# Move the first two weight-block sums of each FFN layer from the Vector engine to GPSIMD

A Trainium2 kernel in raw Bass, reviewed for correctness before it was run.

## The reference

~~~python
import math
import jax, jax.numpy as jnp
from jax import lax
import numpy as np
D_MODEL = 1024
BATCH = 1
SEQ = 512
DEPTH = 4
DEC_BATCH = 8
DEC_SEQ = 1
PAST_LEN = 256
PAGE_SIZE = 128
N_MIXERS = 3
POOL_WINDOWS = (2, 4, 8, 16)
N_POOL_GROUPS = len(POOL_WINDOWS)
POOL_GROUP = D_MODEL // N_POOL_GROUPS
POOL_HIST = max(POOL_WINDOWS) - 1
CONV_WIDTH = 31
CONV_HIST = CONV_WIDTH - 1
N_HEADS = 8
HEAD_DIM = D_MODEL // N_HEADS
QK_DIM = HEAD_DIM // 2
D_FF = -(-8 * D_MODEL // (3 * 256)) * 256
QBLOCK = 128
NORM_EPS = 1e-6
MASK_VALUE = -1e30
N_POOL_LAYERS = len(range(0, DEPTH, N_MIXERS))
N_CONV_LAYERS = len(range(1, DEPTH, N_MIXERS))
N_ATTN_LAYERS = len(range(2, DEPTH, N_MIXERS))
kernel_name = "pool_conv_diffattn_hybrid_step"
def rmsnorm(x, g):
    xf = x.astype(jnp.float32)
    y = xf * lax.rsqrt(jnp.mean(xf * xf, axis=-1, keepdims=True) + NORM_EPS)
    return (y * g.astype(jnp.float32)).astype(x.dtype)
def layernorm(x, g, b):
    xf = x.astype(jnp.float32)
    mu = jnp.mean(xf, axis=-1, keepdims=True)
    xc = xf - mu
    y = xc * lax.rsqrt(jnp.mean(xc * xc, axis=-1, keepdims=True) + NORM_EPS)
    return (y * g.astype(jnp.float32) + b.astype(jnp.float32)).astype(x.dtype)
def alibi_slopes():
    return jnp.exp2(-8.0 * jnp.arange(1, N_HEADS + 1, dtype=jnp.float32) / N_HEADS)
def pool_mix(u, n_hist, w, scale):
    B, L, D = u.shape
    T = L - n_hist
    uf = u.astype(jnp.float32)
    cs = jnp.concatenate([jnp.zeros((B, 1, D), jnp.float32), jnp.cumsum(uf, axis=1)], axis=1)
    hi = np.arange(n_hist + 1, L + 1)
    diffs = []
    for g, win in enumerate(POOL_WINDOWS):
        lo = np.maximum(hi - win, 0)
        cnt = (hi - lo).astype(np.float32)
        sl = slice(g * POOL_GROUP, (g + 1) * POOL_GROUP)
        mean = (cs[:, hi, sl] - cs[:, lo, sl]) / cnt[None, :, None]
        diffs.append(mean - uf[:, n_hist:, sl])
    d = jnp.stack(diffs, axis=2)
    y = jnp.einsum('btgc,gcd->btgd', d, w.astype(jnp.float32)).reshape(B, T, D)
    return (y * scale.astype(jnp.float32)).astype(u.dtype)
def conv_module(h, hist, w_in, b_in, dw, dw_b, ln_g, ln_b, w_out, b_out):
    a = h @ w_in + b_in
    glu = a[..., :D_MODEL] * jax.nn.sigmoid(a[..., D_MODEL:])
    full = jnp.concatenate([hist, glu], axis=1)
    c = lax.conv_general_dilated(full, dw[:, None, :], window_strides=(1,), padding='VALID',
                                 dimension_numbers=('NWC', 'WIO', 'NWC'),
                                 feature_group_count=D_MODEL) + dw_b
    c = jax.nn.silu(layernorm(c, ln_g, ln_b))
    y = c @ w_out + b_out
    return y, full[:, -CONV_HIST:]
def swiglu(h, w_gate, w_up, w_down):
    return (jax.nn.silu(h @ w_gate) * (h @ w_up)) @ w_down
def diff_project(h, w_qkv, q_norm, k_norm):
    B, T, _ = h.shape
    q, k, v = jnp.split(h @ w_qkv, 3, axis=-1)
    q = rmsnorm(q.reshape(B, T, N_HEADS, 2, QK_DIM), q_norm)
    k = rmsnorm(k.reshape(B, T, N_HEADS, 2, QK_DIM), k_norm)
    v = v.reshape(B, T, N_HEADS, HEAD_DIM)
    return q, k, v
def diff_core(q, k, v, q_pos, k_pos, lam):
    s = jnp.einsum('bqhcd,bkhcd->bhcqk', q, k).astype(jnp.float32) * (QK_DIM ** -0.5)
    dist = (q_pos[:, None] - k_pos[None, :]).astype(jnp.float32)
    s = s - alibi_slopes()[None, :, None, None, None] * dist
    s = jnp.where(dist >= 0, s, MASK_VALUE)
    p = jax.nn.softmax(s, axis=-1)
    a = p[:, :, 0] - lam * p[:, :, 1]
    return jnp.einsum('bhqk,bkhd->bqhd', a.astype(v.dtype), v)
def diff_output(o, subln, w_o, lambda_init):
    B, T = o.shape[:2]
    o = rmsnorm(o, subln) * (1.0 - lambda_init)
    return o.reshape(B, T, D_MODEL) @ w_o
def setup_inputs(seed: int = 0) -> dict:
    key = jax.random.key(seed)
    ks = iter(jax.random.split(key, 40))
    f32 = jnp.float32
    def nrm(shape, scale):
        return jax.random.normal(next(ks), shape, f32) * scale
    n_pages = PAST_LEN // PAGE_SIZE
    n_used = DEC_BATCH * n_pages
    n_phys = n_used + n_used // 4
    perm = jax.random.permutation(next(ks), n_phys)
    page_table = perm[:n_used].reshape(DEC_BATCH, n_pages).astype(jnp.int32)
    return {
        "x_prompt": nrm((BATCH, SEQ, D_MODEL), 1.0),
        "x_sample": nrm((DEC_BATCH, DEC_SEQ, D_MODEL), 1.0),
        "state_pool": nrm((N_POOL_LAYERS, DEC_BATCH, POOL_HIST, D_MODEL), 1.0),
        "state_conv": nrm((N_CONV_LAYERS, DEC_BATCH, CONV_HIST, D_MODEL), 0.5),
        "cache_k": nrm((N_ATTN_LAYERS, n_phys, PAGE_SIZE, N_HEADS, 2, QK_DIM), 1.0),
        "cache_v": nrm((N_ATTN_LAYERS, n_phys, PAGE_SIZE, N_HEADS, HEAD_DIM), 1.0),
        "page_table": page_table,
        "norm_mix": 1.0 + nrm((DEPTH, D_MODEL), 0.05),
        "norm_ffn": 1.0 + nrm((DEPTH, D_MODEL), 0.05),
        "pool_w": nrm((N_POOL_LAYERS, N_POOL_GROUPS, POOL_GROUP, POOL_GROUP), POOL_GROUP ** -0.5),
        "pool_scale": 1.0 + nrm((N_POOL_LAYERS, D_MODEL), 0.1),
        "conv_w_in": nrm((N_CONV_LAYERS, D_MODEL, 2 * D_MODEL), D_MODEL ** -0.5),
        "conv_b_in": nrm((N_CONV_LAYERS, 2 * D_MODEL), 0.01),
        "conv_dw": nrm((N_CONV_LAYERS, CONV_WIDTH, D_MODEL), CONV_WIDTH ** -0.5),
        "conv_dw_b": nrm((N_CONV_LAYERS, D_MODEL), 0.01),
        "conv_ln_g": 1.0 + nrm((N_CONV_LAYERS, D_MODEL), 0.05),
        "conv_ln_b": nrm((N_CONV_LAYERS, D_MODEL), 0.01),
        "conv_w_out": nrm((N_CONV_LAYERS, D_MODEL, D_MODEL), D_MODEL ** -0.5),
        "conv_b_out": nrm((N_CONV_LAYERS, D_MODEL), 0.01),
        "attn_w_qkv": nrm((N_ATTN_LAYERS, D_MODEL, 3 * D_MODEL), D_MODEL ** -0.5),
        "attn_q_norm": 1.0 + nrm((N_ATTN_LAYERS, QK_DIM), 0.05),
        "attn_k_norm": 1.0 + nrm((N_ATTN_LAYERS, QK_DIM), 0.05),
        "attn_lq1": nrm((N_ATTN_LAYERS, QK_DIM), 0.1),
        "attn_lk1": nrm((N_ATTN_LAYERS, QK_DIM), 0.1),
        "attn_lq2": nrm((N_ATTN_LAYERS, QK_DIM), 0.1),
        "attn_lk2": nrm((N_ATTN_LAYERS, QK_DIM), 0.1),
        "attn_subln": 1.0 + nrm((N_ATTN_LAYERS, HEAD_DIM), 0.05),
        "attn_w_o": nrm((N_ATTN_LAYERS, D_MODEL, D_MODEL), D_MODEL ** -0.5),
        "ffn_w_gate": nrm((DEPTH, D_MODEL, D_FF), D_MODEL ** -0.5),
        "ffn_w_up": nrm((DEPTH, D_MODEL, D_FF), D_MODEL ** -0.5),
        "ffn_w_down": nrm((DEPTH, D_FF, D_MODEL), D_FF ** -0.5),
    }
def reference(x_prompt, x_sample, state_pool, state_conv, cache_k, cache_v, page_table,
              norm_mix, norm_ffn, pool_w, pool_scale,
              conv_w_in, conv_b_in, conv_dw, conv_dw_b, conv_ln_g, conv_ln_b, conv_w_out, conv_b_out,
              attn_w_qkv, attn_q_norm, attn_k_norm, attn_lq1, attn_lk1, attn_lq2, attn_lk2,
              attn_subln, attn_w_o, ffn_w_gate, ffn_w_up, ffn_w_down):
    xp, xs = x_prompt, x_sample
    Bp, Tp, _ = xp.shape
    Bs, Ts, _ = xs.shape
    past = page_table.shape[1] * PAGE_SIZE
    pool_p, pool_s, conv_p, conv_s = [], [], [], []
    kp_rows, vp_rows, ks_rows, vs_rows = [], [], [], []
    ia = ib = ic = 0
    for i in range(DEPTH):
        kind = i % N_MIXERS
        hp = rmsnorm(xp, norm_mix[i])
        hs = rmsnorm(xs, norm_mix[i])
        if kind == 0:
            yp = pool_mix(hp, 0, pool_w[ia], pool_scale[ia])
            full_s = jnp.concatenate([state_pool[ia], hs], axis=1)
            ys = pool_mix(full_s, POOL_HIST, pool_w[ia], pool_scale[ia])
            pool_p.append(hp[:, -POOL_HIST:])
            pool_s.append(full_s[:, -POOL_HIST:])
            ia += 1
        elif kind == 1:
            cargs = (conv_w_in[ib], conv_b_in[ib], conv_dw[ib], conv_dw_b[ib],
                     conv_ln_g[ib], conv_ln_b[ib], conv_w_out[ib], conv_b_out[ib])
            yp, hist_p = conv_module(hp, jnp.zeros((Bp, CONV_HIST, D_MODEL), hp.dtype), *cargs)
            ys, hist_s = conv_module(hs, state_conv[ib], *cargs)
            conv_p.append(hist_p)
            conv_s.append(hist_s)
            ib += 1
        else:
            lambda_init = 0.8 - 0.6 * math.exp(-0.3 * i)
            lam = (jnp.exp(jnp.sum(attn_lq1[ic].astype(jnp.float32) * attn_lk1[ic].astype(jnp.float32)))
                   - jnp.exp(jnp.sum(attn_lq2[ic].astype(jnp.float32) * attn_lk2[ic].astype(jnp.float32)))
                   + lambda_init)
            q, k, v = diff_project(hp, attn_w_qkv[ic], attn_q_norm[ic], attn_k_norm[ic])
            nb = Tp // QBLOCK
            qb = q.reshape(Bp, nb, QBLOCK, N_HEADS, 2, QK_DIM).transpose(1, 0, 2, 3, 4, 5)
            posb = jnp.arange(Tp).reshape(nb, QBLOCK)
            kpos = jnp.arange(Tp)
            ob = lax.map(lambda a: diff_core(a[0], k, v, a[1], kpos, lam), (qb, posb))
            o = ob.transpose(1, 0, 2, 3, 4).reshape(Bp, Tp, N_HEADS, HEAD_DIM)
            yp = diff_output(o, attn_subln[ic], attn_w_o[ic], lambda_init)
            kp_rows.append(k)
            vp_rows.append(v)
            qn, kn, vn = diff_project(hs, attn_w_qkv[ic], attn_q_norm[ic], attn_k_norm[ic])
            k_past = cache_k[ic][page_table].reshape(Bs, past, N_HEADS, 2, QK_DIM)
            v_past = cache_v[ic][page_table].reshape(Bs, past, N_HEADS, HEAD_DIM)
            k_all = jnp.concatenate([k_past, kn.astype(k_past.dtype)], axis=1)
            v_all = jnp.concatenate([v_past, vn.astype(v_past.dtype)], axis=1)
            os_ = diff_core(qn, k_all, v_all, past + jnp.arange(Ts), jnp.arange(past + Ts), lam)
            ys = diff_output(os_, attn_subln[ic], attn_w_o[ic], lambda_init)
            ks_rows.append(kn)
            vs_rows.append(vn)
            ic += 1
        xp = xp + yp
        xs = xs + ys
        xp = xp + swiglu(rmsnorm(xp, norm_ffn[i]), ffn_w_gate[i], ffn_w_up[i], ffn_w_down[i])
        xs = xs + swiglu(rmsnorm(xs, norm_ffn[i]), ffn_w_gate[i], ffn_w_up[i], ffn_w_down[i])
    return (xp, xs, jnp.stack(pool_p), jnp.stack(pool_s), jnp.stack(conv_p), jnp.stack(conv_s),
            jnp.stack(kp_rows), jnp.stack(vp_rows), jnp.stack(ks_rows), jnp.stack(vs_rows))
_drawn_inputs = setup_inputs
def setup_inputs(seed=0):
    import zlib
    import numpy as np
    out = dict(_drawn_inputs(seed))
    spreads = {}
    factors = {'conv_b_in': 5.381,
     'conv_dw_b': 5.619,
     'conv_ln_b': 8.0,
     'conv_b_out': 6.76,
     'attn_q_norm': 3.366,
     'attn_lq1': 4.852,
     'attn_lk1': 200.0,
     'attn_lq2': 61.032,
     'attn_lk2': 64.0,
     'attn_subln': 3.813}
    for name, (base, spread) in spreads.items():
        noise = np.random.default_rng([zlib.crc32(name.encode()), seed]).standard_normal(out[name].shape)
        drawn = base * np.exp(spread * noise) if base else spread * noise
        out[name] = __import__('jax').numpy.asarray(drawn.astype(out[name].dtype))
    for name, factor in factors.items():
        out[name] = (out[name] * factor).astype(out[name].dtype)
    return out
~~~

## The kernel before

This version passed the check below.

Parts that the change does not touch are left out, as marked.

~~~python
import math
from contextlib import ExitStack
import numpy as np
import concourse.bass as bass
from concourse import mybir
F32 = mybir.dt.float32
F32R = mybir.dt.float32r
I32 = mybir.dt.int32
ALU = mybir.AluOpType
ACT = mybir.ActivationFunctionType
AX = mybir.AxisListType
P = 128
D = 1024
KT = D // P
SEQ, DEC = 512, 8
T = SEQ + DEC
HALF = T // 2
FF = 2816
FT = FF // P
HEADS, QK = 8, 64
PAST, PAGE = 256, 128
WINDOWS = (2, 4, 8, 16)
HIST_P, HIST_C, TAPS = 15, 30, 31
EPS = 1e-6
LAMBDA_INIT = 0.8 - 0.6 * math.exp(-0.3 * 2)
SCALE = QK ** -0.5
TAIL_P = HIST_P + DEC
TAIL_C = HIST_C + DEC
FH = 11
PLAIN = 4
PAIRS_OF = (range(0, FH - PLAIN), range(FH - PLAIN, 2 * FH - PLAIN))
PAIRS = 2 * FH - PLAIN
LOADS, DOWN, DOWN_M = [], [], []
# ... lines 34 to 41 left out
FFN_UNITS, FFN_TILES = _u, _m
UNIT_LOAD = {at_[1]: l for l, at_ in enumerate(LOADS) if at_[0] == "unit"}
PAIR_LOAD = {at_[1]: l for l, at_ in enumerate(LOADS) if at_[0] == "pair" and at_[2] == 0}
ORDER = [("pool0", 2, 8), ("ffn0", FFN_UNITS, FFN_TILES), ("conv_in", 16, 16), ("conv_out", 8, 8),
         ("ffn1", FFN_UNITS, FFN_TILES), ("qkv", 24, 24), ("w_o", 8, 8),
         ("ffn2", FFN_UNITS, FFN_TILES), ("pool1", 2, 8), ("ffn3", FFN_UNITS, FFN_TILES)]
UNIT, TILE = {}, {}
# ... lines 49 to 52 left out
UNITS = _u
V_MIX, V_FFN, V_PSCALE, V_BIN, V_DWB, V_LNG, V_LNB, V_BOUT, V_DW, V_QN, V_KN, V_SUB = (
    0, 32, 64, 80, 96, 104, 112, 120, 128, 376, 377, 378)
C_ID, C_BLK, C_DIST, C_POS, C_SEL, C_HALF, C_DIAG = 0, 128, 256, 768, 1024, 1056, 1058
N_CONST = C_DIAG + 32
BAND = P + max(WINDOWS)
B_MAIN, B_EDGE, B_HIST, B_SMP, B_OWN = 0, 4 * BAND, 4 * BAND + 64, 4 * BAND + 96, 4 * BAND + 104
N_BAND = B_OWN + KT
SS, ROOT, RSTD = 0, 5, 10
def sample_row(b, h=0):
    return 32 * (b % 4) + HEADS * (b // 4) + h
KEY_BANKS = DEC * HEADS // 2
TURN_BANK = (0, 1, 2, 0, 1, 2, 3, 1)
def key_takes(n):
    return n // 3 + 1 if n % 3 == 2 else 2 * (n // 3) + n % 3 + 1
class At:
# ... lines 69 to 73 left out
    def v(self):
        return self.start if self.i is None else self.i * self.step + self.start
    def slot(self, depth):
        assert self.step % depth == 0
        return self.start % depth
    def turn(self, depth):
        assert self.step % depth == 0
        return At(self.start // depth, self.step // depth, self.i)
def raw_of(n):
# ... lines 83 to 87 left out
    return n + off
def raw_of_pair(layer, j):
    return At(UNIT[f"ffn{layer}"] + (len(LOADS) - FFN_UNITS) * layer + PAIR_LOAD[j])
def at(start, step, i):
    return At(start + step * i) if isinstance(i, int) else At(start, step, i)
# ... lines 93 to 96 left out
XIN = {1: 0, 2: 1, 3: 2, 4: 3, 5: 4, 7: 5}
PIECES = (((0, 0), (P, 1)), ((0, 2),), ((0, 3),))
MIX = {"pool0": 0, "conv": 9, "attn": 17, "pool1": 26}
VEC_LOADS = (8, 7)
DVE_TILES, POOL_TILES, PE_TILES = (1, 3), (0, 2), (4, 5, 6, 7)
SHIFTS, ROUNDS = 4, 8
ZW = SEQ + SHIFTS * (ROUNDS - 1)
TAPS_IN_LOOP = (0, 4, 10, 17, 23, 30, 46, 62)
PRODUCTS_IN_LOOP = (4, 12, 20, 28, 36, 44, 56, 62)
BY_SP = 8
DIAGONALS_AT = (1, 6, 11, 20)
STORED = {"pool0": 2, "conv": 4, "attn": 4 + 2 * HEADS, "pool1": 6 + 2 * HEADS, "end": 4 + 2 * HEADS + 2 * KT}
# ... lines 109 to 135 left out
def trunk_step(nc, x_prompt, x_sample, state_pool, state_conv, cache_k, cache_v, page_table,
# ... lines 137 to 143 left out
    with ctx:
# ... lines 145 to 165 left out
        sq = fixed("sq", [P, 2, T])
        raw = fixed("raw", [P, 4, 1024])
        w_hi = [fixed(f"w_hi{s}", [P, 1024], F32R) for s in range(2)]
        w_lo = [fixed(f"w_lo{s}", [P, 1024], F32R) for s in range(2)]
# ... lines 170 to 213 left out
        take = overlay(stage_at)
        w_sum = take("w_sum", [P, 4, 512])
        begun = [take(f"begun{n}", [P, HALF]) for n in range(3)]
        with_t1 = take("with_t1", [P, HALF])
# ... lines 218 to 251 left out
        POOL_IN = ((x_rows, xs_rows, hist_rows, band_c, stage), (x_turned, xs_l, hist_l, band_l, rows_l))
# ... lines 253 to 307 left out
        R = P
# ... lines 309 to 324 left out
        k_place = v_page[0:2] + in_xin[0:2] + in_mix
        w_o_slot = raw_of(At(UNIT["w_o"])).slot(4)
        assert w_o_slot <= 2
        in_raw = raw[:, w_o_slot:w_o_slot + 2, :]
        v_place = [in_xin[2], v_page[0], v_page[1], v_page[2], in_raw, v_page[3], in_xin[0], in_xin[1]]
        y_sb = nc.alloc_sbuf_tensor_at("y_sb", [P, KT, SEQ + P], F32, offset=xin_at)
        acc = nc.alloc_psum_tensor("acc", [P, 4, 512], F32)
        pair = nc.alloc_psum_tensor("pair", [P, 2, 512], F32)
        bank6 = nc.alloc_psum_tensor("bank6", [P, 512], F32)
        bank7 = nc.alloc_psum_tensor("bank7", [P, 512], F32)
        bank = [bank6, bank7]
        def sem(name):
            return ctx.enter_context(nc.semaphore(name))
        landed = [sem(f"landed{s}") for s in range(4)]
        split_hi, split_lo = sem("split_hi"), sem("split_lo")
        units_done = sem("units_done")
# ... lines 341 to 385 left out
        block = ctx.enter_context(nc.Block())
        blk_hi, blk_lo, blk_done = sem("blk_hi"), sem("blk_lo"), sem("blk_done")
        w_summed, x_scaled, x_summed = sem("w_summed"), sem("x_scaled"), sem("x_summed")
        xs_hi_ok, xs_lo_ok = sem("xs_hi_ok"), sem("xs_lo_ok")
        begun_ok, joined, new_scaled = sem("begun_ok"), sem("joined"), sem("new_scaled")
        XS = ((xn0, xn0_hi, xn0_lo, slice(0, 4)), (xn0, xn0_hi, xn0_lo, slice(4, 8)), (xt, xt_hi, xt_lo, 1),
              (xt, xt_hi, xt_lo, 0), (xt, xt_hi, xt_lo, 2))
        XS = [(own[:, k], hi[:, k], lo[:, k]) for own, hi, lo, k in XS]
        XS += [(xn1[:, 4:8], late_hi[:, 1], late_lo[:, 1]), (xt3[:], late_hi[:, 0], late_lo[:, 0])]
        X_SUMMED = (0, 0, 2, 1, 4, 0, 3)
        X_READ = (1, 3, 3, 2, 4, 0, 3)
        BLOCK_W = [(t[:, 0, :], t[:, 1, :]) for t in (block0, block1, block2)]
        BLOCK_W += [(w_hi[b // 2][:, b % 2 * 512:b % 2 * 512 + 512], w_lo[b // 2][:, b % 2 * 512:b % 2 * 512 + 512]) for b in range(4)]
        EARLY_W = [(t[:, 0, :], t[:, 1, :]) for t in early]
        W_SUM = (None, None, 1, 0, 2, 3, None)
# ... lines 401 to 404 left out
        def block_of(b, q):
            if b < 2:
                return raw[:, q.slot(4), 512 * b:512 * b + 512]
            if b == 6:
                return raw[:, (q + 1).slot(4), 512:1024]
            return w_sum[:, W_SUM[b], :]
        def smp_bank(q):
            return acc[:, 1, :] if q else bank7[:]
# ... lines 413 to 419 left out
        TP = {"start": 0, "conv": 12, "pool1": 18, "end": 34}
        @block.sync
        def _(sp):
            def into_raw(slot, src, cols):
                sp.dma_start(raw[:, slot, 0:cols].rearrange("p (k c) -> p k c", c=src.shape[-1]), src).then_inc(landed[slot], 16)
            def load(n, src, cols=1024):
                if n.start >= 4:
                    sp.wait_ge(split_lo, n.start - 3)
                into_raw(raw_of(n).slot(4), src, cols)
            def tiles(w, k0, k1, col):
                return w[k0 * P:k1 * P, col].rearrange("(k p) c -> p k c", p=P)
# ... lines 431 to 433 left out
            def load_ffn(layer):
                base = UNIT[f"ffn{layer}"]
                base_load = raw_of(At(base)).start
                def gate_up(g, f):
# ... lines 438 to 441 left out
                for l, (kind, n, g) in enumerate(LOADS):
# ... lines 443 to 446 left out
                    else:
                        sp.wait_ge(blk_lo, 7 * (PAIRS * layer + n4 + 1))
                    if kind == "pair":
                        src = gate_up(g, PLAIN + n)
# ... lines 451 to 530 left out
            load_ffn(2)
            sp.wait_ge(blk_done, 7 * 3 * PAIRS)
            sp.dma_start(band_l[:], shape_constants[:, N_CONST:N_CONST + N_BAND]).then_inc(bands_in, 16)
            sp.dma_start(hist_l[:], state_pool[1].rearrange("b j d -> (b j) d")).then_inc(hist_in, 16)
# ... lines 535 to 546 left out
        def _(pe):
            def half_products(m, h, w_tile, s, k_hi, k_lo, start, stop):
                b = 2 * m.slot(2) + h
                for t, (w, v) in enumerate(((w_hi[s], k_hi), (w_hi[s], k_lo), (w_lo[s], k_hi))):
                    last = pe.matmul(acc[:, b, 0:HALF], w[:, w_tile * P:(w_tile + 1) * P],
# ... lines 552 to 558 left out
            def unit(n, m, hi, lo, k0=0, k1=KT, kn_=KT, before=None):
# ... lines 560 to 562 left out
                for k in range(k0, k1):
                    if before is not None:
                        before(k)
                    last = tile_products(m, k - k0, n.slot(2), hi[:, k, :], lo[:, k, :], k == 0, k == kn_ - 1)
                last.then_inc(units_done, 1)
            def means(r):
# ... lines 569 to 602 left out
            def pool(q):
# ... lines 604 to 622 left out
                def group(g):
# ... lines 624 to 626 left out
                    for mt in range(2):
# ... lines 628 to 632 left out
                        for k in range(2):
                            last = tile_products(m, ((g % 2) * 2 + k) * 2 + mt, n.slot(2),
                                                 mix_hi[:, 2 * g + k, :], mix_lo[:, 2 * g + k, :], k == 0, k == 1)
                        last.then_inc(units_done if (g % 2, mt) == (1, 1) else tile_done, 1)
# ... lines 637 to 705 left out
            def ffn(layer):
                u, m0, r = UNIT[f"ffn{layer}"], TILE[f"ffn{layer}"], 2 * layer + 1
                first_unit(At(u), At(m0), r, XIN[r])
                for j in range(1, 2 * PLAIN):
                    unit(At(u + j), At(m0 + j), xin_hi, xin_lo)
                def block(J, b):
                    pe.wait_ge(blk_lo, 7 * J + b + 1)
                    pe.wait_ge(xs_lo_ok, 7 * layer + b + 1)
                    hi, lo = block_w(J - PAIRS * layer, b)
                    _, x_hi, x_lo = XS[b]
                    for k in range(4):
# ... lines 717 to 721 left out
                def seven_blocks(j, tiles_done):
                    J = PAIRS * layer + j
# ... lines 724 to 782 left out
            def conv_mixer():
# ... lines 784 to 844 left out
                for k in range(KT + 2):
                    for i, t in ((0, k), (1, k - 2)):
                        if 0 <= t < KT:
# ... lines 848 to 857 left out
                            else:
                                last = tile_products(At(m0 + i), t, At(u + i).slot(2), mix_hi[:, t, :], mix_lo[:, t, :], t == 0, t == KT - 1)
                            if t == KT - 1:
                                last.then_inc(units_done, 1)
                for i in range(2, KT):
                    unit(At(u + i), At(m0 + i), mix_hi, mix_lo)
            def attention():
# ... lines 865 to 1052 left out
                def half_unit(i, h):
                    n, m = At(UNIT["w_o"] + i), At(TILE["w_o"] + i)
                    for k in range(KT):
# ... lines 1056 to 1058 left out
                        if (i, h) == (0, 0) and k >= 6:
                            pe.wait_ge(mix_lo_ok, MIX["attn"] + k + 1)
                        last = half_products(m, h, k, n.slot(2), mix_hi[:, k, :], mix_lo[:, k, :], k == 0, k == KT - 1)
                    return last
                pe.wait_ge(split_lo, UNIT["w_o"] + 2)
# ... lines 1064 to 1080 left out
            pool(0)
            ffn(0)
            conv_mixer()
            ffn(1)
            attention()
            ffn(2)
            pool(1)
            ffn(3)
        @block.scalar
        def _(act):
# ... lines 1091 to 1095 left out
            def split(n, cols=1024):
                q = raw_of(n)
                act.wait_ge(landed[q.slot(4)], (q.turn(4).v + 1) * 16)
                if n.start >= 2:
                    act.wait_ge(units_done, (n + -1).v)
                act.activation(w_hi[n.slot(2)][:, 0:cols], raw[:, q.slot(4), 0:cols], ACT.Copy).then_inc(split_hi, 1)
            def squares(r, m, c):
                if r > 1 or m.start >= 2:
# ... lines 1104 to 1198 left out
            def take_tile(n, k, src):
                take_batch(n, x[:, k, 0:SEQ], src)
            def ffn(layer):
                u, m0, r = UNIT[f"ffn{layer}"], TILE[f"ffn{layer}"], 2 * layer + 1
                token_scale(r)
                if layer == 0:
# ... lines 1205 to 1216 left out
                def high(j, b):
                    q, J = raw_of_pair(layer, j), PAIRS * layer + j
                    if b < 2:
                        act.wait_ge(landed[q.slot(4)], (q.turn(4).v + 1) * 16)
                    elif b == 6:
                        act.wait_ge(landed[(q + 1).slot(4)], ((q + 1).turn(4).v + 1) * 16)
                    else:
                        act.wait_ge(w_summed, 4 * J + (3, 1, 2, 4)[b - 2])
                    act.activation(block_w(j, b)[0], block_of(b, q), ACT.Copy).then_inc(blk_hi, 1)
                def h_high(f):
                    act.wait_ge(h_ready, FT * layer + f + 1)
                    act.activation(h_hi[:, f % FH, :], h2[:], ACT.Copy).then_inc(h_hi_ok, 1)
                def copy_begun(J, b):
                    act.wait_ge(blk_done, 7 * J + b + 1)
                    if J:
                        act.wait_ge(joined, 4 * J - 3 + b // 2)
                    if J == PAIRS * layer and b == 0:
                        act.wait_ge(sg_ready, FT * layer + PLAIN)
                    act.activation(begun[b // 2][:], pair[:, J % 2, 0:HALF], ACT.Copy).then_inc(begun_ok, 1)
                for c in range(PLAIN):
# ... lines 1237 to 1249 left out
                    else:
# ... lines 1251 to 1254 left out
                        x_high(5)
                        copy_begun(PAIRS * layer, 0)
                        high(0, 5)
                        x_high(6)
# ... lines 1259 to 1265 left out
                def join(j, ahead, last):
                    J, f = PAIRS * layer + j, PLAIN + j
                    for b in range(7):
                        if b == 6:
# ... lines 1270 to 1547 left out
            pool(0)
            ffn(0)
            conv_mixer()
            ffn(1)
            attention()
            ffn(2)
            pool(1)
            ffn(3)
        @block.vector
        def _(dve):
# ... lines 1558 to 1562 left out
            def split(n, cols=1024):
                dve.wait_ge(split_hi, (n + 1).v)
                if n.start >= 2:
                    dve.wait_ge(units_done, (n + -1).v)
                dve.tensor_tensor(w_lo[n.slot(2)][:, 0:cols], raw[:, raw_of(n).slot(4), 0:cols],
                                  w_hi[n.slot(2)][:, 0:cols].bitcast(F32), ALU.subtract).then_inc(split_lo, 1)
            def accumulator(m):
                b = 2 * m.slot(2)
                return acc[:, b:b + 2, 0:HALF]
            def next_low(xi, m, gain):
                dve.wait_ge(xin_hi_ok, m.v + (8 * xi + 1))
                g = vec[:, gain + m.start:gain + m.start + 1] if m.i is None else vec[:, bass.ds((m + gain).v, 1)]
                dve.scalar_tensor_tensor(tile_of(xin_lo, m), tile_of(x, m), g, tile_of(xin_hi, m).bitcast(F32),
                                         ALU.mult, ALU.subtract).then_inc(xin_lo_ok, 1)
            def pool(q):
                u, m0, mix = UNIT[f"pool{q}"], TILE[f"pool{q}"], MIX[f"pool{q}"]
                gain = V_MIX + 24 * q
                band = POOL_IN[q][3]
                def low(m):
                    dve.wait_ge(mix_hi_ok, mix + m + 1 + (m > 1))
                    dve.scalar_tensor_tensor(mix_lo[:, m, 0:SEQ], pair[:, m % 2, :], vec[:, gain + m:gain + m + 1],
                                             mix_hi[:, m, 0:SEQ].bitcast(F32), ALU.mult, ALU.subtract).then_inc(mix_lo_ok, 1)
                def update(m):
                    if m % 4 == 3:
# ... lines 1587 to 1639 left out
                dve.wait_ge(mix_hi_ok, mix + 3)
                dve.tensor_tensor(mix_lo[:, :, SEQ:T], smp_diff[:], mix_hi[:, :, SEQ:T].bitcast(F32), ALU.subtract)\
                   .then_inc(mix_lo_ok, 1)
                low(2)
# ... lines 1644 to 1674 left out
            def lambdas():
                dve.wait_ge(lam_exps, 1)
                step(dve.tensor_tensor(neg_lam[:], lam_tmp[:, QK + 1:QK + 2], lam_tmp[:, QK:QK + 1], ALU.subtract))
                step(dve.tensor_scalar(neg_lam[:], neg_lam[:], -LAMBDA_INIT, None, ALU.add))
                step(dve.tensor_scalar(sub_gain[:], vec[:, V_SUB:V_SUB + 1], 1.0 - LAMBDA_INIT, None, ALU.mult))
# ... lines 1680 to 1682 left out
            def ffn(layer):
                u, m0, r = UNIT[f"ffn{layer}"], TILE[f"ffn{layer}"], 2 * layer + 1
                dve.wait_ge(rstd_ready, r + 1)
                if layer == 2:
# ... lines 1687 to 1695 left out
                def x_low(b):
# ... lines 1697 to 1699 left out
                    own, hi, lo = XS[b]
                    dve.tensor_tensor(lo, own, hi.bitcast(F32), ALU.subtract).then_inc(xs_lo_ok, 1)
                def w_sum_2(j):
                    q, J = raw_of_pair(layer, j), PAIRS * layer + j
                    gate, up = (raw[:, (q + g).slot(4), :] for g in range(2))
                    for g in range(2):
                        dve.wait_ge(landed[(q + g).slot(4)], ((q + g).turn(4).v + 1) * 16)
                    if J:
                        dve.wait_ge(blk_lo, 7 * J - 2)
                    dve.tensor_tensor(w_sum[:, 0, :], up[:, 0:512], up[:, 512:1024], ALU.add).then_inc(w_summed, 1)
                    dve.tensor_tensor(w_sum[:, 2, :], gate[:, 0:512], up[:, 0:512], ALU.subtract).then_inc(w_summed, 1)
                    dve.wait_ge(w_summed, 4 * J + 1)
                    dve.tensor_tensor(w_sum[:, 1, :], w_sum[:, 0, :], gate[:, 0:512], ALU.subtract).then_inc(w_summed, 1)
                def w_sum_4(j):
                    q, J = raw_of_pair(layer, j), PAIRS * layer + j
                    dve.wait_ge(w_summed, 4 * J + 3)
                    if J:
                        dve.wait_ge(blk_lo, 7 * J - 1)
                    dve.tensor_tensor(w_sum[:, 3, :], raw[:, q.slot(4), 512:1024], w_sum[:, 1, :], ALU.subtract).then_inc(w_summed, 1)
                def low(j, b):
                    dve.wait_ge(blk_hi, 7 * (PAIRS * layer + j) + b + 1)
                    hi, lo = block_w(j, b)
                    dve.tensor_tensor(lo, block_of(b, raw_of_pair(layer, j)), hi.bitcast(F32), ALU.subtract).then_inc(blk_lo, 1)
                def h_low(f):
                    dve.wait_ge(h_hi_ok, FT * layer + f + 1)
                    dve.tensor_tensor(h_lo[:, f % FH, :], h2[:], h_hi[:, f % FH, :].bitcast(F32), ALU.subtract).then_inc(h_lo_ok, 1)
                for c in range(PLAIN):
                    n, f = At(u + 2 * c), FT * layer + c
                    if c + 1 == PLAIN:
                        w_sum_2(0)
                        w_sum_4(0)
                    dve.wait_ge(units_done, n.start + 1)
                    if c:
                        dve.wait_ge(sg_ready, f)
                    dve.tensor_tensor(halves(gate_n[:]), accumulator(At(0)), halves(rstd[:]), ALU.mult).then_inc(evacuated, 1)
                    if c + 1 < PLAIN:
                        split(n + 2)
                    else:
                        for b in range(4):
                            low(0, b)
                    if c == 0:
                        for k in range(4):
                            scaled(k)
                    if c + 2 == PLAIN:
                        x_low(1)
                        x_low(2)
                    if c == 1:
                        dve.wait_ge(x_scaled, layer + 1)
                        dve.wait_ge(stored, 16 * STORED[("pool0", "conv", "attn", "pool1")[layer]])
                        for to, a, b, made in ((xt[:, 0], xn1[:, 0:4], xn0[:, 0:4], 0), (xt[:, 1], xn1[:, 4:8], xt[:, 0], 1),
                                         (xt3[:], xn0[:, 4:8], xt[:, 1], 2), (xt[:, 2], xn1[:, 4:8], xn1[:, 0:4], 0)):
                            if made:
                                dve.wait_ge(x_summed, 4 * layer + made)
                            dve.tensor_tensor(to, a, b, ALU.subtract).then_inc(x_summed, 1)
                    dve.wait_ge(units_done, n.start + 2)
                    dve.tensor_tensor(halves(up2[:]), accumulator(At(1)), halves(rstd[:]), ALU.mult).then_inc(evacuated, 1)
                    if c + 1 == PLAIN:
                        low(0, 4)
                        x_low(4)
                        for b in (5, 6):
                            x_low(b)
                            low(0, b)
                    dve.wait_ge(sg_ready, f + 1)
                    dve.wait_ge(evacuated, m0 + 2 * c + 2)
                    dve.tensor_tensor(h2[:], up2[:], silu2[:], ALU.mult).then_inc(h_ready, 1)
                    if c + 1 < PLAIN:
                        split(n + 3)
                        h_low(c)
                    else:
                        w_sum_2(1)
                    if c == 0:
                        for k in range(4, KT):
                            last = scaled(k)
                        last.then_inc(x_scaled, 1)
                    if c + 3 == PLAIN:
                        x_low(0)
                    if c + 2 == PLAIN:
                        x_low(3)
                def join(j, ahead, last):
                    J, f = PAIRS * layer + j, PLAIN + j
                    gate_0, only_t1, gate_1 = (block_bank(J, b) for b in (1, 3, 5))
                    for b in range(7):
                        dve.wait_ge(blk_done, 7 * J + b + 1)
                        if b == 1:
                            dve.wait_ge(begun_ok, 3 * J + 1)
                            dve.tensor_tensor(silu2[:, 0:HALF], gate_0, begun[0][:], ALU.add).then_inc(joined, 1)
                        if b == 3:
                            dve.wait_ge(begun_ok, 3 * J + 2)
                            dve.tensor_tensor(with_t1[:], only_t1, begun[1][:], ALU.add).then_inc(joined, 1)
                        if b == 4:
                            dve.wait_ge(begun_ok, 3 * J + 3)
# ... lines 1791 to 1804 left out
                        if b == 5 and j + 2 <= PAIRS_OF[j >= PAIRS_OF[1][0]][-1]:
                            w_sum_2(j + 2)
                    if last:
                        h_low(f)
                gain = {0: V_MIX + 8, 1: V_MIX + 16, 2: None, 3: None}[layer]
                def down_first():
                    for c in range(KT):
# ... lines 1812 to 1815 left out
                        else:
                            w_sum_2(j)
                            w_sum_4(j)
                            for b in range(5):
# ... lines 1820 to 1824 left out
                        else:
                            for b in (5, 6):
                                low(j, b)
                            w_sum_2(j + 1)
                def down(i):
                    for c in range(4):
# ... lines 1831 to 1865 left out
            def conv_mixer():
# ... lines 1867 to 1932 left out
                for k in range(KT):
                    dve.tensor_tensor(halves(conv[:, k, :]), halves(conv[:, k, :]), acc[:, 0:2, 0:HALF], ALU.subtract).then_inc(cent, 1)
                dve.wait_ge(crstd, 1)
                for j in range(KT + 2):
                    if j < KT:
                        dve.tensor_tensor(glu[:, j, 0:T], conv[:, j, :], sq[:, 0, :], ALU.mult).then_inc(cnorm, 1)
                    if j >= 2:
                        k = j - 2
                        dve.wait_ge(mix_hi_ok, MIX["conv"] + k + 1)
                        dve.tensor_tensor(mix_lo[:, k, :], conv[:, k, :], mix_hi[:, k, :].bitcast(F32), ALU.subtract).then_inc(mix_lo_ok, 1)
                u = UNIT["conv_out"]
                for i in range(KT):
# ... lines 1945 to 1949 left out
            def attention():
# ... lines 1951 to 2076 left out
                def head_low(h):
                    dve.wait_ge(mix_hi_ok, MIX["attn"] + 1 + h)
                    dve.scalar_tensor_tensor(mix_lo[:, h, 0:SEQ], acc[:, TURN_BANK[h], :], sub_gain[:], mix_hi[:, h, 0:SEQ].bitcast(F32),
                                             ALU.mult, ALU.subtract).then_inc(mix_lo_ok, 1)
                dve.wait_ge(roots_ok, 1)
                factors(o_tmp[:, 2, :], o_tmp[:, 0, :], o_tmp[:, 1, :], o_max[:].rearrange(flat))
# ... lines 2083 to 2119 left out
                for t in range(2):
                    here = slice(SEQ + 4 * t, SEQ + 4 * t + 4)
                    ins = dve.scalar_tensor_tensor(mix_lo[:, :, here],
                                                   bank7[:, 0:R].rearrange("p (g u h) -> p u h g", g=4, u=4)[:, t], sub_gain[:],
                                                   mix_hi[:, :, here].bitcast(F32), ALU.mult, ALU.subtract)
                ins.then_inc(mix_lo_ok, 1)
                u = UNIT["w_o"]
# ... lines 2127 to 2131 left out
            pool(0)
            ffn(0)
            conv_mixer()
            ffn(1)
            attention()
            ffn(2)
            pool(1)
            ffn(3)
        @block.gpsimd
        def _(pool_e):
# ... lines 2142 to 2173 left out
                step(pool_e.memset(rows_s[:], 0.0))
            row = [0]
            def rows(src):
                n = src.shape[0]
                r = row[0]
                while n:
                    t, p0 = divmod(r, P)
                    k = min(n, P - p0)
                    pool_e.dma_start(vec_rows[p0:p0 + k, t, :], src[src.shape[0] - n:src.shape[0] - n + k, :])\
                          .then_inc(vecs_in[t > 0], 16)
                    r, n = r + k, n - k
                row[0] = r
            for src in (norm_mix, norm_ffn, pool_scale, conv_b_in, conv_dw_b, conv_ln_g, conv_ln_b, conv_b_out,
                        conv_dw[0]):
                rows(src.rearrange("l (k p) -> (l k) p", p=P))
            for j, src in enumerate((attn_q_norm, attn_k_norm)):
                for c in range(2):
                    pool_e.dma_start(vec_rows[120 + j:121 + j, 2, c * QK:(c + 1) * QK], src).then_inc(vecs_in[1], 16)
            pool_e.dma_start(vec_rows[122:123, 2, :], attn_subln).then_inc(vecs_in[1], 16)
            for j, src in enumerate((attn_lq1, attn_lk1, attn_lq2, attn_lk2)):
                pool_e.dma_start(lam_rows[:, j, :], src[0].partition_broadcast(P)).then_inc(lam_in, 16)
            for q in range(2):
                if q:
                    state_rows(1)
                add_squares(6 * q + 1)
                if q == 0:
                    state_rows(0)
                if q:
                    break
                add_squares(2)
                def diagonals(j):
                    pool_e.tensor_tensor(diag_z[j % 3][:], const[:, C_DIAG:C_DIAG + 32].unsqueeze(1).unsqueeze(1).to_broadcast([P, ROUNDS, 4, 32]),
                                         taps_z[:, :, :, j].rearrange("p c r -> p r c").unsqueeze(3).to_broadcast([P, ROUNDS, 4, 32]),
                                         ALU.mult).then_inc(diag_ready, 1)
                pool_e.wait_ge(consts_in, 16)
                for t, i in enumerate(POOL_TILES):
                    out = conv[:, i, 0:SEQ]
                    for w in range(1, TAPS):
                        p = (TAPS - 1) * t + w - 1
                        if t == 1 and w in DIAGONALS_AT:
                            j = DIAGONALS_AT.index(w)
                            if j == 0:
                                pool_e.wait_ge(taps_in, 256)
                            if j == 3:
                                pool_e.wait_ge(tile_stacked, 1)
                            diagonals(j)
                        pool_e.wait_ge(prod_ready, TAPS * t + w + 1)
                        if w > 1:
                            pool_e.wait_ge(prod_added, p)
                        pool_e.tensor_tensor(out, out, prod_p[:, p % 3, :], ALU.add).then_inc(prod_added, 1)
                k = slice(0, 4)
                pool_e.wait_ge(glu_ready, KT)
                pool_e.wait_ge(tp_taken, TP["conv"] + 4)
                pool_e.wait_ge(prod_added, (TAPS - 1) * len(POOL_TILES))
                step(pool_e.tensor_copy(hist_c[:, k, :, HIST_C], glu[:, k, HIST_C + SEQ:HIST_C + T]))
                pool_e.tensor_tensor(prod_s0[:], hist_c[:, k], sample_taps(k), ALU.mult).then_inc(smp_tapped, 1)
                store_stage(TP["conv"] + 6, HIST_C, conv_state_p[0, 0], conv_state_s[0, :, HIST_C - 1, :])
                add_squares(3)
                add_squares(4)
                k_out = k_rows_p[0, 0].rearrange("(b p) h c d -> p b h (c d)", p=P)
                v_out = v_rows_p[0, 0].rearrange("(b p) h d -> p b h d", p=P)
                def save(dst, h, src):
                    to = dst[:].rearrange("p (g u h) -> p h u g", g=4, u=4)
                    pool_e.tensor_copy(to[:, h, 0:2, :], src[:, SEQ:T].rearrange("p (u g) -> p u g", u=2)).then_inc(saved_s, 1)
                pool_e.wait_ge(consts_in, 16)
                pool_e.wait_ge(stored, 16 * STORED["conv"])
                step(pool_e.memset(q_cols[:], 0.0))
                pool_e.wait_ge(units_done, UNIT["qkv"])
                for h in range(HEADS + 1):
                    if h < HEADS:
                        if h >= 2:
                            pool_e.wait_ge(s_taken, 3 * (h - 1))
                        pool_e.tensor_scalar(bias_h[:, h % 2, :], const[:, C_DIST:C_DIST + SEQ], 2.0 ** -(h + 1) / SCALE, 0.0,
                                             ALU.mult, ALU.add).then_inc(bias_ready, 1)
                        pool_e.wait_ge(evacuated, TILE["qkv"] + 3 * h + 3)
                        save(vs, h, v_raw)
                        pool_e.wait_ge(qkn_ready, 2 * h + 2)
                        for c in range(2):
                            here = slice(c * QK, (c + 1) * QK)
                            pool_e.tensor_copy(q_cols[here, :, :, h, 2 * h + c], qn[here, SEQ:T].rearrange("p (t g) -> p t g", t=2))\
# ... lines 2254 to 2257 left out
                        g = h - 1
                        pool_e.wait_ge(t_taken, 2 * g + 2)
                        pool_e.dma_start(k_out[:, :, g, :], k_tok[:, g % 2]).then_inc(rows_stored[g % 2], 16)
                        pool_e.dma_start(v_out[:, :, g, :], v_tok[:, g % 2]).then_inc(rows_stored[g % 2], 16)
                pool_e.memset(a_cols[:], 0.0).then_inc(dec_zeroed, 1)
                pool_e.wait_ge(t_ready, HEADS)
                pool_e.wait_ge(qk_ready, 3 * HEADS)
                pool_e.memset(select[:], 0.0).then_inc(dec_zeroed, 1)
                pool_e.wait_ge(factors_ok, 1)
                scale = o_tmp[:, 2, :].rearrange("p (b h) -> p b h", b=4)
                for h in range(HEADS):
                    if h == 3:
                        pool_e.wait_ge(select_ok, 1)
                    pool_e.tensor_tensor(o_tok[:, :, h, :], o_tok[:, :, h, :], scale[:, :, h:h + 1].to_broadcast([P, 4, P]), ALU.mult)\
                          .then_inc(o_scaled, 1)
                pool_e.wait_ge(rows_s_taken, 2)
                for b in range(DEC):
                    rows_b = slice(sample_row(b), sample_row(b) + HEADS)
                    pool_e.dma_start(k_rows_s[0, b, 0].rearrange("h c d -> h (c d)"), ks_rows_sb[rows_b, :]).then_inc(stored, 16)
                    pool_e.dma_start(v_rows_s[0, b, 0], vs_rows_sb[rows_b, :]).then_inc(stored, 16)
                add_squares(5)
                add_squares(6)
            for m in range(KT - 1):
                tb = TP["end"] + 2 * m
                pool_e.wait_ge(tp_taken, tb + 1)
                pool_e.dma_start(y_prompt[0].rearrange("(b p) c -> p b c", p=P)[:, :, m * P:(m + 1) * P],
                                 y_sb[:, m, 0:SEQ].rearrange("p (b c) -> p b c", b=4)).then_inc(stored, 16)
                pool_e.wait_ge(tp_taken, tb + 2)
                pool_e.dma_start(y_sample[:, 0, m * P:(m + 1) * P], y_sb[0:DEC, m, SEQ:SEQ + P]).then_inc(stored, 16)
OUTPUTS = (("y_prompt", (1, SEQ, D)), ("y_sample", (DEC, 1, D)),
           ("pool_state_p", (2, 1, HIST_P, D)), ("pool_state_s", (2, DEC, HIST_P, D)),
           ("conv_state_p", (1, 1, HIST_C, D)), ("conv_state_s", (1, DEC, HIST_C, D)),
           ("k_rows_p", (1, 1, SEQ, HEADS, 2, QK)), ("v_rows_p", (1, 1, SEQ, HEADS, P)),
           ("k_rows_s", (1, DEC, 1, HEADS, 2, QK)), ("v_rows_s", (1, DEC, 1, HEADS, P)))
INPUTS = ("x_prompt", "x_sample", "state_pool", "state_conv", "cache_k", "cache_v", "page_table",
          "norm_mix", "norm_ffn", "pool_w", "pool_scale", "conv_w_in", "conv_b_in", "conv_dw", "conv_dw_b",
          "conv_ln_g", "conv_ln_b", "conv_w_out", "conv_b_out", "attn_w_qkv", "attn_q_norm", "attn_k_norm",
          "attn_lq1", "attn_lk1", "attn_lq2", "attn_lk2", "attn_subln", "attn_w_o",
          "ffn_w_gate", "ffn_w_up", "ffn_w_down")
def kernel(**inputs):
    from concourse import bacc
    from concourse.bass_utils import run_bass_kernel_spmd
    nc = bacc.Bacc("TRN2", target_bir_lowering=False, num_devices=1)
    arrays, args = {}, []
    for name in INPUTS:
        a = np.ascontiguousarray(inputs[name])
        arrays[f"in_{name}"] = a
        args.append(nc.dram_tensor(f"in_{name}", a.shape, mybir.dt.from_np(a.dtype), kind="ExternalInput").ap())
    arrays["in_shape_constants"] = constants()
    args.append(nc.dram_tensor("in_shape_constants", (P, N_CONST + N_BAND), F32, kind="ExternalInput").ap())
    for name, shape in OUTPUTS:
        args.append(nc.dram_tensor(f"out_{name}", shape, F32, kind="ExternalOutput").ap())
# ... lines 2310 to 2313 left out
~~~

## The change

Each FFN layer forms sums and differences of gate and up weight blocks in `w_sum` before splitting them into high and low parts. The change gives the three early sums of pairs 0 and 1 to the GPSIMD engine, which is otherwise idle at that point of the layer, and so shortens the Vector engine's work at the hand-over from plain units to block pairs. The Vector engine keeps the fourth sum (`w_sum_4`) and all sums from pair 2 on. Both engines count on the same semaphore `w_summed`, and an extra wait on it keeps their turns in order.

~~~diff
--- before.py
+++ after.py
@@ -1725,9 +1725,8 @@
                     dve.tensor_tensor(h_lo[:, f % FH, :], h2[:], h_hi[:, f % FH, :].bitcast(F32), ALU.subtract).then_inc(h_lo_ok, 1)
                 for c in range(PLAIN):
                     n, f = At(u + 2 * c), FT * layer + c
                     if c + 1 == PLAIN:
-                        w_sum_2(0)
                         w_sum_4(0)
                     dve.wait_ge(units_done, n.start + 1)
                     if c:
                         dve.wait_ge(sg_ready, f)
@@ -1764,10 +1763,8 @@
                     dve.tensor_tensor(h2[:], up2[:], silu2[:], ALU.mult).then_inc(h_ready, 1)
                     if c + 1 < PLAIN:
                         split(n + 3)
                         h_low(c)
-                    else:
-                        w_sum_2(1)
                     if c == 0:
                         for k in range(4, KT):
                             last = scaled(k)
                         last.then_inc(x_scaled, 1)
@@ -2191,14 +2188,30 @@
                     pool_e.dma_start(vec_rows[120 + j:121 + j, 2, c * QK:(c + 1) * QK], src).then_inc(vecs_in[1], 16)
             pool_e.dma_start(vec_rows[122:123, 2, :], attn_subln).then_inc(vecs_in[1], 16)
             for j, src in enumerate((attn_lq1, attn_lk1, attn_lq2, attn_lk2)):
                 pool_e.dma_start(lam_rows[:, j, :], src[0].partition_broadcast(P)).then_inc(lam_in, 16)
+            def ffn(layer):
+                def w_sum_2(j):
+                    q, J = raw_of_pair(layer, j), PAIRS * layer + j
+                    gate, up = (raw[:, (q + g).slot(4), :] for g in range(2))
+                    for g in range(2):
+                        pool_e.wait_ge(landed[(q + g).slot(4)], ((q + g).turn(4).v + 1) * 16)
+                    if J:
+                        pool_e.wait_ge(w_summed, 4 * J)
+                        pool_e.wait_ge(blk_lo, 7 * J - 2)
+                    pool_e.tensor_tensor(w_sum[:, 0, :], up[:, 0:512], up[:, 512:1024], ALU.add).then_inc(w_summed, 1)
+                    pool_e.tensor_tensor(w_sum[:, 2, :], gate[:, 0:512], up[:, 0:512], ALU.subtract).then_inc(w_summed, 1)
+                    pool_e.wait_ge(w_summed, 4 * J + 1)
+                    pool_e.tensor_tensor(w_sum[:, 1, :], w_sum[:, 0, :], gate[:, 0:512], ALU.subtract).then_inc(w_summed, 1)
+                for j in range(2):
+                    w_sum_2(j)
             for q in range(2):
                 if q:
                     state_rows(1)
                 add_squares(6 * q + 1)
                 if q == 0:
                     state_rows(0)
+                ffn(3 * q)
                 if q:
                     break
                 add_squares(2)
                 def diagonals(j):
@@ -2228,8 +2241,9 @@
                 step(pool_e.tensor_copy(hist_c[:, k, :, HIST_C], glu[:, k, HIST_C + SEQ:HIST_C + T]))
                 pool_e.tensor_tensor(prod_s0[:], hist_c[:, k], sample_taps(k), ALU.mult).then_inc(smp_tapped, 1)
                 store_stage(TP["conv"] + 6, HIST_C, conv_state_p[0, 0], conv_state_s[0, :, HIST_C - 1, :])
                 add_squares(3)
+                ffn(1)
                 add_squares(4)
                 k_out = k_rows_p[0, 0].rearrange("(b p) h c d -> p b h (c d)", p=P)
                 v_out = v_rows_p[0, 0].rearrange("(b p) h d -> p b h d", p=P)
                 def save(dst, h, src):
@@ -2275,8 +2289,9 @@
                     rows_b = slice(sample_row(b), sample_row(b) + HEADS)
                     pool_e.dma_start(k_rows_s[0, b, 0].rearrange("h c d -> h (c d)"), ks_rows_sb[rows_b, :]).then_inc(stored, 16)
                     pool_e.dma_start(v_rows_s[0, b, 0], vs_rows_sb[rows_b, :]).then_inc(stored, 16)
                 add_squares(5)
+                ffn(2)
                 add_squares(6)
             for m in range(KT - 1):
                 tb = TP["end"] + 2 * m
                 pool_e.wait_ge(tp_taken, tb + 1)
~~~

## The check

The check is the build for the chip, then a run in the instruction-level simulator with its race detector on. The run must end, and the outputs must be finite and agree with the reference within bounds. The ways it can end:

A. it passes
B. a data race: two accesses to the same memory (SBUF, PSUM or DRAM) that nothing orders, a PSUM bank conflict among them
C. a semaphore race: a wait that different increments can meet, or an increment or clear that is not ordered with a wait and can change what the wait sees
D. deadlock or hang: instructions wait on each other for ever, whether the build finds the cycle, the simulator stops, or the run times out
E. NaN or inf turns up in an output or on the way
F. wrong values: finite, but they differ from the reference by more than the check allows
G. a read of memory that was never written or still holds another tile's data, or an access out of bounds
H. the build refuses the kernel: no space, an operand or instruction that the hardware rules do not allow, or a check of the builder such as low-precision accumulation
I. the chip stops the program with an error

## The review, before the run

Let B = 18·layer, the first pair index J of a layer (PAIRS = 18).

**Counts on `w_summed`, which now has two writers.**
- GPSIMD `w_sum_2(0)` takes the count from 4B to 4B+3. For B > 0 it first waits `w_summed >= 4 * J`, so the previous layer's last Vector increment is in.
- Vector `w_sum_4(0)` waits 4B+3 and makes 4B+4.
- GPSIMD `w_sum_2(1)` waits 4(B+1) = 4B+4 and makes 4B+7.
- Vector `w_sum_4(1)` waits 4(B+1)+3 = 4B+7. `w_sum_2(2)` follows it on the same engine, since it overwrites `w_sum[:, 1]`, which `w_sum_4(1)` reads.
- The increments of the two engines therefore form one chain. ACT's thresholds `(3, 1, 2, 4)[b - 2]` keep their meaning. Pairs 0 and 1 are summed once per layer, because both Vector calls are deleted. `join` begins at pair 2 and `down_first` restarts at the second half.

**Reads after writes inside GPSIMD.** The third sum reads `w_sum[:, 0]` from the first. The Trainium skill (GPSIMD Engine Reference) says consecutive Pool instructions do not order the eight cores. The wait `4 * J + 1` covers this, and the first instruction's increment comes before the second's.

**Reuse of `w_sum`.** `W_SUM` maps blocks 2, 3, 4, 5 to rows 1, 0, 2, 3. Pair 1 overwrites rows 0 to 2. It waits `blk_lo >= 7 * J - 2` = 7B+5, which is `low(0, 0..4)`. Each `low` waited for ACT's `high`, so both readers are done. `w_sum_4(0)` reads row 1, and the 4B+4 wait covers that read. Row 3 stays with the Vector engine.

**`raw`.** GPSIMD waits for both `landed` slots itself. `w_sum_4(0)` and `w_sum_4(1)` no longer follow a Vector wait on `landed`. They get the ordering through GPSIMD's increment to 4J+3. `low` gets it through ACT and `blk_hi`. SP refills a pair's slots only after `blk_lo` reaches 7(J+1). That includes block 2, whose `high` needed 4J+3, so GPSIMD's reads are finished. The same chain orders the next `landed` increment behind GPSIMD's wait.

**The overlay, least trusted.** `w_sum` is taken at `stage_at`, so it can share bytes with the staging rows still being stored. The Vector engine passed `dve.wait_ge(stored, ...)` at c = 1 before its sums at c = 3. GPSIMD issues those stores and has no such wait in `ffn`.

An indirect chain exists:
- `raw` has four slots. With eight plain units loaded first, pair 0 is loads 8 and 9, which replace units 4 and 5.
- SP must then wait for `split_lo` of unit u+5. That is `split(n + 3)` at c = 1, placed after the `stored` wait.
- GPSIMD waits for the up half's `landed` before its first write, so it follows DMA, Vector, SP, DMA, GPSIMD.

The `LOADS` construction is hidden, but the visible `blk_lo` branch with `n4` fits a distance of four. Between that split and c = 3 the shown Vector code adds no other release of the staging area. Older tenants (conv, attention, pool 1) are behind the Vector engine's entry into the layer.

**Deadlock.** Pair 0 needs only splits from c = 0 and 1. Pair 1 needs `w_sum_4(0)` and `low(0, 4)`, which need pair 0's sums and ACT. GPSIMD's preceding work (`add_squares(1, 3, 5, 7)` and the stores counted in `STORED`) is already needed by DVE before or at c = 1. The following `add_squares(2, 4, 6)` serve the next norm. GPSIMD issues no load after `ffn` that the layer waits for. No cycle appears.

**Legality and numerics.** Operands are fp32 SBUF tiles of [128, 512], like the existing `prod_p` adds. PSUM is not touched, which the skill's PSUM page forbids to GPSIMD. The operations and their order per element are unchanged. The names used are in closure scope, and `raw_of_pair` yields constant `At` values as before.

Chances: A 0.85, B 0.06, C 0.03, D 0.03, E 0.003, F 0.01, G 0.007, H 0.008, I 0.002.

Forecast: A

## The result

The version failed with a data race.

~~~text
RaceCondition: Single-core race (core 0)
WRITE(silu2_99) without proper synchronization with prior op READ(silu2_99) which is DVE instruction #105, but this WRITE is only synchronized with DVE instructions through #98.
Prior Instruction I-22934 : DVE TensorTensor wait:S[evacuated]>=16 out=[dt.float32@h2_102_set:[[520, 128], [1, 520]]] in=[dt.float32@up2_101_set:[[520, 128], [1, 520]], dt.float32@silu2_99_set:[[520, 128], [1, 520]]] op=AluOpType.mult  update:S[h_ready]++1
Current Instruction I-22940 : DVE TensorTensor wait:S[begun_ok]>=1 out=[dt.float32@silu2_99_set:[[520, 128], [1, 260]]] in=[dt.float32@bank6_set:[[512, 128], [1, 260]], dt.float32@begun0_95_set:[[260, 128], [1, 260]]] op=AluOpType.add  update:S[joined]++1
~~~

## The repair

A later version passed the same check. Against the failing version:

~~~diff
--- before.py
+++ after.py
@@ -1773,18 +1773,20 @@
                     if c + 2 == PLAIN:
                         x_low(3)
                 def join(j, ahead, last):
                     J, f = PAIRS * layer + j, PLAIN + j
                     gate_0, only_t1, gate_1 = (block_bank(J, b) for b in (1, 3, 5))
                     for b in range(7):
                         dve.wait_ge(blk_done, 7 * J + b + 1)
                         if b == 1:
                             dve.wait_ge(begun_ok, 3 * J + 1)
+                            if j == 0:
+                                dve.wait_ge(h_ready, FT * layer + PLAIN)
                             dve.tensor_tensor(silu2[:, 0:HALF], gate_0, begun[0][:], ALU.add).then_inc(joined, 1)
                         if b == 3:
                             dve.wait_ge(begun_ok, 3 * J + 2)
                             dve.tensor_tensor(with_t1[:], only_t1, begun[1][:], ALU.add).then_inc(joined, 1)
                         if b == 4:
                             dve.wait_ge(begun_ok, 3 * J + 3)
                             dve.tensor_tensor(up_1, only_t1, begun[2][:], ALU.add).then_inc(joined, 1)
                         if b == 5:
                             dve.wait_ge(joined, 4 * J + 2)
~~~

## Why

**The two instructions.** The message prints enough to place both.

- The prior one is `dve.tensor_tensor(h2[:], up2[:], silu2[:], ALU.mult).then_inc(h_ready, 1)`. Its wait is `evacuated >= 16`. The code has `m0 + 2 * c + 2`, and `pool0` has 8 tiles, so m0 = 8 in layer 0. This gives c = 3, the last plain tile. It reads all 520 columns of `silu2`.
- The current one is `dve.tensor_tensor(silu2[:, 0:HALF], gate_0, begun[0][:], ALU.add)` in `join`. Its wait `begun_ok >= 1` is `3 * J + 1` with J = 0, so it belongs to the first pair of layer 0. It writes columns 0 to 259.

Both run on the Vector engine. The detector does not accept program order there. It wants a wait that shows the earlier instruction, or a later one on the same engine, as complete.

**What the Vector engine had waited for.** Counting the printed Vector instructions back from #105 gives:

- `low(0, 6)` #104, `x_low(6)` #103, `low(0, 5)` #102, `x_low(5)` #101;
- `x_low(4)` #100, `low(0, 4)` #99, the `up2` product #98.

Instruction #98 carries the increment that `dve.wait_ge(evacuated, m0 + 2 * c + 2)` observes. That is the "through #98" of the message. The count assumes that the omitted lines of `x_low` add no counted instruction, and it fits exactly.

Between #105 and the add, the printed `join` waits only on `blk_done` and `begun_ok`. In the printed code, PE's blocks wait on `blk_lo` and `xs_lo_ok`. ACT's `copy_begun` waits on `blk_done` and `sg_ready`. None of these waits on `h_ready`.

**What was there before.** The deleted `w_sum_2(1)` stood directly after the `h2` product in the same trip. Before its third sum stood `dve.wait_ge(w_summed, 4 * J + 1)`. For J = 1 that is 5, the increment of its own first sum, issued after the `h2` product. Seeing that sum complete covered the `h2` product.

The other own-engine wait in that function, `blk_lo >= 7 * J - 2` = 5, reaches only `low(0, 4)`, #99 in the failing run, which is issued before the `h2` product. It would not have been enough. Moving that call to GPSIMD thus took away a fence that two unrelated uses of `silu2` had relied on.

**The repair.** The lines that act are `if j == 0:` and `dve.wait_ge(h_ready, FT * layer + PLAIN)`. Every printed increment of `h_ready` is on the Vector engine. Going by the threshold `FT * layer + f + 1` in `h_high`, a layer adds one for each of 4 plain products and 18 pair products, which is FT = 22; the lines of the pair products are left out. At j = 0 the threshold is therefore met exactly by the c = 3 product.

The write now waits for the completion of the instruction that reads `silu2`. This orders the two accesses and is a cure, not a way of quieting the check. It holds for each layer, since the threshold carries `FT * layer`.

The repair touches nothing else. The GPSIMD `w_sum_2`, the wait `w_summed >= 4 * J`, the overlay and the deleted `w_sum_2(0)` stay as they were, and that version passed.

**Not settled.** The failing run stopped at the first conflict. The evidence does not show whether the later add into `up_1`, or the next write of `h2`, would have been flagged too. Moving `w_sum_2(1)` back to the Vector engine would presumably have restored the fence (not run).

## On a chip

Harm on a chip is not shown. Both accesses run on the Vector engine, whose queue the Trainium skill (TensorE: Matmul & The Clock Gate) calls strict FIFO. The skill's VectorE page measures stale data only for an unguarded read after a write, and nothing shown measures a write after a read between two Vector instructions, so the checker's objection is certain and damage is open.

## The review in hindsight

The review followed the buffers of the code that moved and not those of the Vector code around it. It wrote "Pairs 0 and 1 are summed once per layer, because both Vector calls are deleted", and there treated the deletion as a matter of sum counts.

It even noted that "`w_sum_4(0)` and `w_sum_4(1)` no longer follow a Vector wait on `landed`". It followed that loss for `raw` alone and did not ask what else the deleted waits had ordered. `silu2`, `up2` and `h2` do not appear in it.

The printed code raised the question. The body of the deleted call held `dve.wait_ge(w_summed, 4 * J + 1)`, an own-engine wait on a sum issued after the `h2` product. The next printed user of `silu2` is the add in `join`, guarded only by `blk_done` and `begun_ok`. Some ACT and PE lines that could have closed the chain are left out, so the suspicion could be raised but not fully proved.

The place it trusted least, the overlay, was not flagged and was left unchanged in the version that passed. Its `w_summed` counts likewise stood unchanged there.

## What to carry to other kernels

When work moves from one engine to another, list every wait that leaves the first engine with it, and ask what each wait ordered besides its own operands. Where the awaited increment must come from one of the engine's own compute instructions, the race detector also takes the compute instructions issued before that one as complete, and unrelated buffers may rely on that. For each buffer used on both sides of the removed code, find the wait that still covers the earlier use, for a write after a read as well. Program order between two compute instructions on the Vector engine does not satisfy the race detector.
